# A change to a kernel

A Trainium2 kernel in raw Bass for eight cores. Each change is traced through the code before it is run; then its result is given, and at the end why.

## The inputs

From the reference program:

~~~python
D_MODEL = 1024
BATCH = 4
SEQ = 4096
DEPTH = 1
D_MIX = D_MODEL
W_A = D_MIX // 2
W_B = D_MIX - W_A
CHUNK = 128
HEADS_A = 8
DH_A = W_A // HEADS_A
SPATIAL_INIT_STD = 0.02
S5_GROUP = 16
S5_GROUPS = W_B // S5_GROUP
S5_STATE = 64
DT_MIN = 1e-3
DT_MAX = 1e-1
N_EXPERT_GROUPS = 4
EXPERTS_PER_GROUP = 8
TOP_K = 2
D_EXPERT = 256
PLE_DIM = 256
EPS = 1e-6
kernel_name = "hymba_gmlp_s5_hmoe_block"
def setup_inputs(seed: int = 0) -> dict:
    key = jax.random.key(seed)
    ks = iter(jax.random.split(key, 40))
    L, D = DEPTH, D_MODEL
    G, P, C = S5_GROUPS, S5_STATE, S5_GROUP
    NG, EPG, F = N_EXPERT_GROUPS, EXPERTS_PER_GROUP, D_EXPERT
    nrm = lambda shape, std: jax.random.normal(next(ks), shape, jnp.float32) * std
    gain = lambda shape: 1.0 + nrm(shape, 0.02)
    n_idx = jnp.arange(P, dtype=jnp.float32)
    return {
        "x": nrm((BATCH, SEQ, D), 1.0),
        "p": nrm((L, BATCH, SEQ, PLE_DIM), 1.0),
        "norm1": gain((L, D)),
        "w_in": nrm((L, D, 2 * W_A + W_B), D ** -0.5),
        "sgu_norm": gain((L, W_A)),
        "w_spatial": nrm((L, HEADS_A, CHUNK, CHUNK), SPATIAL_INIT_STD),
        "b_spatial": gain((L, HEADS_A, CHUNK)),
        "a_re": -0.5 + nrm((L, G, P), 0.01),
        "a_im": math.pi * n_idx[None, None, :] + nrm((L, G, P), 0.01),
        "log_dt": jax.random.uniform(next(ks), (L, G), jnp.float32, math.log(DT_MIN), math.log(DT_MAX)),
        "b_re": nrm((L, G, P, C), (2 * C) ** -0.5),
        "b_im": nrm((L, G, P, C), (2 * C) ** -0.5),
        "c_re": nrm((L, G, C, P), (2 * P) ** -0.5),
        "c_im": nrm((L, G, C, P), (2 * P) ** -0.5),
        "d_skip": nrm((L, W_B), 1.0),
        "w_glu": nrm((L, W_B, 2 * W_B), W_B ** -0.5),
        "b_glu": nrm((L, 2 * W_B), 0.02),
        "out_norm_a": gain((L, W_A)),
        "out_norm_b": gain((L, W_B)),
        "w_out": nrm((L, D_MIX, D), D_MIX ** -0.5),
        "norm2": gain((L, D)),
        "w_coarse": nrm((L, D, NG), D ** -0.5),
        "b_coarse": nrm((L, NG), 0.01),
        "w_fine": nrm((L, NG, D, EPG), D ** -0.5),
        "b_fine": nrm((L, NG, EPG), 0.01),
        "w_gate_e": nrm((L, NG, EPG, D, F), D ** -0.5),
        "w_up_e": nrm((L, NG, EPG, D, F), D ** -0.5),
        "w_down_e": nrm((L, NG, EPG, F, D), F ** -0.5),
        "norm3": gain((L, D)),
        "w_ple_gate": nrm((L, D, D), D ** -0.5),
        "w_ple_proj": nrm((L, PLE_DIM, D), PLE_DIM ** -0.5),
        "final_norm": gain((D,)),
    }
~~~

## The kernel

This version passes the check below. Parts that the changes do not touch are left out, as marked.

~~~python
import math
import numpy as np
import ml_dtypes
from contextlib import ExitStack
import concourse.bass as bass
import concourse.mybir as mybir
from concourse.bass_utils import run_bass_kernel_spmd
F32 = mybir.dt.float32
BF16 = mybir.dt.bfloat16
I32 = mybir.dt.int32
# ... lines 11 to 21 stand in the diff
GELU = AF.Gelu_apprx_tanh
def _is_psum_key(k):
    if isinstance(k, tuple):
# ... lines 25 to 31 stand in the diff
        self.keys = tuple(keys) if isinstance(keys, (list, tuple)) else (keys,)
    def __getitem__(self, idx):
        return V(self.ap[idx], self.keys)
    def rk(self, *keys):
        return V(self.ap, keys)
    def re(self, pattern, **kw):
        return V(self.ap.rearrange(pattern, **kw), self.keys)
    def bc(self, shape):
# ... lines 40 to 45 stand in the diff
        self.ops = []
        self.es = ExitStack()
# ... lines 48 to 53 stand in the diff
        self.dmas_since_barrier = []
# ... lines 55 to 61 stand in the diff
        name = f"p{self.uid}"
        t = (es or self.es).enter_context(self.nc.psum_tensor(name, list(shape), dtype))
        return V(t[:], key or name)
    def _s(self, k):
        s = self.st.get(k)
        if s is None:
            s = self.st[k] = {"w": [], "r": [], "war": []}
        return s
    def add(self, eng, fn, reads=(), writes=(), pwrites=(), is_dma=False, extra_deps=(), cls=None):
        op = Op()
        op.eng = eng
        op.fn = fn
        op.signal = False
# ... lines 75 to 80 stand in the diff
            deps.update(s["w"])
            if _is_psum_key(k):
                for r_ in s["r"]:
                    if self.ops[r_].eng != eng:
                        deps.add(r_)
            s["r"].append(op.idx)
        for k in writes:
            s = self._s(k)
            deps.update(s["r"])
            deps.update(s["w"])
            deps.update(s["war"])
            s["w"] = [op.idx]
            s["r"] = []
            s["war"] = []
        for k in pwrites:
            s = self._s(k)
            if s["r"]:
                s["war"] = list(s["r"]) + list(s["w"])
                s["r"] = []
                s["w"] = []
            deps.update(s["war"])
            s["w"].append(op.idx)
        deps.discard(op.idx)
        if is_dma:
            cls = cls or ("sw" if eng == "pool" else "hw")
            base, cnt = DMA_CLS[cls]
            k = self.cls_n.get(cls, 0)
            self.cls_n[cls] = k + 1
# ... lines 109 to 115 stand in the diff
        op.deps = deps
        self.ops.append(op)
        return op
    def barrier(self):
        deps = set(self.last.values()) | set(self.dmas_since_barrier)
# ... lines 121 to 123 left out
        self.st = {k: v for k, v in self.st.items() if k in self.keep}
    def emit(self, final_wait_keys=()):
        nc = self.nc
        self.add("sp", None, reads=final_wait_keys)
# ... lines 128 to 142 left out
        sems = {e: self.es.enter_context(nc.semaphore(f"sem_{e}")) for e in engs}
        dsem = [self.es.enter_context(nc.semaphore(f"dsem{i}")) for i in range(N_DMA_SEMS)]
# ... lines 145 to 151 stand in the diff
                    if dop.is_dma:
                        key = ("d", dop.slot)
                        val = dop.target
                    else:
# ... lines 156 to 158 left out
                        val = dop.seq
                    if val > need.get(key, 0):
                        need[key] = val
                if op.is_dma:
                    key = ("d", op.slot)
                    val = op.target - 16
                    if val > need.get(key, 0):
                        need[key] = val
                for key, val in need.items():
                    if waited.get(key, 0) >= val:
                        continue
                    waited[key] = val
# ... lines 171 to 182 stand in the diff
                run("pe", e)
            @block.scalar
            def _(e):
                run("act", e)
            @block.vector
            def _(e):
# ... lines 189 to 194 stand in the diff
                run("sp", e)
        self.es.close()
    def _rw(self, out, ins, pw):
        reads = []
# ... lines 199 to 203 left out
        return dict(reads=reads, writes=list(out.keys))
# ... lines 205 to 207 left out
    def tt(self, out, a, b, op, eng="dve", pw=False):
        self.add(eng, lambda e: e.tensor_tensor(out=out.ap, in0=a.ap, in1=b.ap, op=op), **self._rw(out, (a, b), pw))
    def ts(self, out, a, s1, op0, s2=None, op1=None, eng="dve", pw=False):
        kw = {}
        if op1 is not None:
            kw["op1"] = op1
        self.add(eng, lambda e: e.tensor_scalar(out=out.ap, in0=a.ap, scalar1=self._a(s1), scalar2=self._a(s2), op0=op0, **kw),
                 **self._rw(out, (a, s1, s2), pw))
    def stt(self, out, a, s, b, op0, op1, pw=False):
        self.add("dve", lambda e: e.scalar_tensor_tensor(out=out.ap, in0=a.ap, scalar=self._a(s), in1=b.ap, op0=op0, op1=op1),
                 **self._rw(out, (a, s, b), pw))
    def actf(self, out, a, func, scale=None, bias=None, accum=None, pw=False):
        kw = {}
        if scale is not None:
            kw["scale"] = self._a(scale)
        if bias is not None:
            kw["bias"] = self._a(bias)
        rw = self._rw(out, (a, scale, bias), pw)
        if accum is not None:
            kw["accum_out"] = accum.ap
            rw.setdefault("writes", [])
            rw["writes"] = list(rw["writes"]) + list(accum.keys)
        self.add("act", lambda e: e.activation(out=out.ap, in_=a.ap, func=func, **kw), **rw)
    def cp(self, out, a, eng="dve", pw=False):
        if eng == "act":
            self.add("act", lambda e: e.copy(out=out.ap, in_=a.ap), **self._rw(out, (a,), pw))
        else:
            self.add(eng, lambda e: e.tensor_copy(out=out.ap, in_=a.ap), **self._rw(out, (a,), pw))
    def mm(self, out, lhsT, rhs, start, stop):
        self.add("pe", lambda e: e.matmul(out.ap, lhsT=lhsT.ap, rhs=rhs.ap, start=start, stop=stop),
                 reads=list(lhsT.keys) + list(rhs.keys), pwrites=list(out.keys))
    def tr(self, out, a, ident):
        self.add("pe", lambda e: e.transpose(out=out.ap, in_=a.ap, identity=ident.ap),
                 reads=list(a.keys) + list(ident.keys), pwrites=list(out.keys))
    def scan(self, out, d0, d1, init):
        self.add("dve", lambda e: e.tensor_tensor_scan(out=out.ap, data0=d0.ap, data1=d1.ap, initial=self._a(init),
                                                        op0=ALU.mult, op1=ALU.add),
                 **self._rw(out, (d0, d1, init), True))
    def recip(self, out, a):
        self.add("dve", lambda e: e.reciprocal(out=out.ap, in_=a.ap), **self._rw(out, (a,), False))
    def dma(self, out, a, q="sp", pw=False, cls=None, **kw):
        oap = self._a(out)
        iap = self._a(a)
        rd = list(a.keys) if isinstance(a, V) else []
# ... lines 252 to 278 stand in the diff
    I = {}
    def din(name, shape, dt=F32):
        I[name] = nc.dram_tensor(name, list(shape), dt, kind="ExternalInput").ap()
# ... lines 282 to 288 stand in the diff
    din("are", [128, 16]); din("aim", [128, 16]); din("ldt", [128, 16])
    din("bre", [128, 256]); din("bim", [128, 256]); din("cre", [128, 256]); din("cim", [128, 256])
# ... lines 291 to 317 stand in the diff
    P.add("dve", lambda e: e.memset(nhalf.ap, -0.5), writes=["nhalf"])
    def rstd_from_ss(ss, n, tmp, out):
        P.ts(tmp, ss, 1.0 / n, ALU.mult, s2=EPS, op1=ALU.add, eng="pool")
        P.tt(out, tmp, nhalf, ALU.pow, eng="pool")
    def norm_tm(src, dst_bf, scratch, ss, tmp, rstd, lo_bf=None, xf=None):
        P.actf(scratch, src, AF.Square, accum=ss)
        rstd_from_ss(ss, 1024, tmp, rstd)
        if lo_bf is None:
            P.stt(dst_bf, src, rstd, gbc, ALU.mult, ALU.mult)
        else:
# ... lines 328 to 335 stand in the diff
    rho = P.tile([128, 16], F32, "rho", es=es_a)
    Rr = P.tile([128, 16, NSEG], F32, "Rr", es=es_a); Ri = P.tile([128, 16, NSEG], F32, "Ri", es=es_a)
    QTp = P.tile([128, 32, 2, 128], BF16, "QTp", es=es_a)
    MT = P.tile([128, 32, 128], BF16, "MT", es=es_a)
    PT = P.tile([128, 16, 2, 128], BF16, "PT", es=es_a)
# ... lines 341 to 347 stand in the diff
    P.dma(are, I["are"]); P.dma(aim, I["aim"]); P.dma(ldt, I["ldt"])
    bre = sm([128, 16, 16]); bim = sm([128, 16, 16]); cre = sm([128, 16, 16]); cim = sm([128, 16, 16])
# ... lines 350 to 363 left out
    def newt(shape=(128, 16)):
# ... lines 365 to 369 left out
        P.tt(orr, t1, t2, ALU.subtract, pw=True); P.tt(oi, t3, t4, ALU.add, pw=True)
# ... lines 371 to 400 left out
    cc = [1.0] + [(-1.0) ** k / math.factorial(2 * k) for k in range(1, 8)]
# ... lines 402 to 408 left out
    for _ in range(4):
# ... lines 410 to 428 left out
        sh = (128, 16, n)
# ... lines 430 to 449 left out
        sh = (128, 16, n)
# ... lines 451 to 469 left out
    with ExitStack() as es_sp:
# ... lines 471 to 480 left out
        for q2 in range(8):
            pt_ = ps_t[q2 % 2]
            for k_ in range(2):
                gp = q2 * 2 + k_
                for ri, pn in ((0, PNr), (1, PNi)):
                    P.tr(pt_[:, 2 * k_ + ri, :], pn[:, gp].re("p i c -> p (i c)"), ident)
# ... lines 487 to 502 stand in the diff
    T1 = P.tile([128, 8, NSEG], F32, "T1", es=es_a); T2 = P.tile([128, 8, NSEG], F32, "T2", es=es_a)
    TA = P.tile([128, 8, NSEG], F32, "TA", es=es_a); TB = P.tile([128, 8, NSEG], F32, "TB", es=es_a)
# ... lines 505 to 525 left out
    es_ps = ExitStack()
# ... lines 527 to 535 left out
    def A_front(blk):
        main = blk >= 2
        src = I["x"] if main else I["xprev"]
        t0 = (blk % 2) * 1024
        zb = Zb2[blk % 2]; ub = Ub2[blk % 2]
        for half in range(2):
            for tl in range(4):
# ... lines 543 to 549 stand in the diff
                P.actf(xnb[tl], xs_, AF.Copy, scale=srs[k])
            for rnd in range(2):
                for dq in range(4):
                    dc = rnd * 4 + dq
                    for tl in range(4):
                        P.tr(psN_q(dq)[:, tl * 128:(tl + 1) * 128], xnb[tl][:, dc * 128:(dc + 1) * 128], identb)
                for dq in range(4):
                    dc = rnd * 4 + dq
# ... lines 558 to 573 left out
    def A_level1(blk, halves=(0, 1)):
# ... lines 575 to 612 left out
    def A_out(blk, part):
        t0 = (blk % 2) * 1024
# ... lines 615 to 658 left out
        for ct in range(4):
# ... lines 660 to 662 left out
            dst = mixTb[:, ct, t0:t0 + 1024].re("p (c j) -> p j c", j=8)
# ... lines 664 to 676 left out
    A_out(2, 1)
    A_out(3, 0)
# ... lines 679 to 687 stand in the diff
    P.dma(Winv, I["w_in"][:, 512:1024].rearrange("(c p) f -> p c f", p=128), q="pool")
    Wout = P.tile([128, 8, 1024], BF16, "Wout", es=es_b)
# ... lines 690 to 700 left out
    def ring(n, shape, dt, name):
# ... lines 702 to 712 left out
    es_ps = ExitStack()
# ... lines 714 to 727 left out
        for dc in range(8):
# ... lines 729 to 732 left out
        for dc in range(8):
            P.mm(psU[t % 2], xnTt[t % 2][:, dc, :], Winu[:, dc, :], dc == 0, dc == 7)
        for dc in range(8):
# ... lines 736 to 743 left out
        for hh in range(8):
# ... lines 745 to 757 left out
    def b_s7(t):
        cols = slice(t * 128, (t + 1) * 128)
        for hh in range(2):
            o = psD[:, hh * 512:(hh + 1) * 512]
            for kk in range(8):
                lhs = mTa[t % 2][:, kk, :] if kk < 4 else mixTb[:, kk - 4, cols]
                P.mm(o, lhs, Wout[:, kk, hh * 512:(hh + 1) * 512], kk == 0, kk == 7)
        P.tt(h_tm[:, t, :].rk(("h", t)), xsb2[t % 2], psD, ALU.add)
# ... lines 766 to 789 stand in the diff
    P.cp(wrh, wrf); P.tt(wrl, wrf, wrh, ALU.subtract)
    def ringn(n, shape, dt, name):
# ... lines 792 to 798 left out
    es_ps = ExitStack()
# ... lines 800 to 805 left out
        P.actf(sq2, hk2(t), AF.Square, accum=ss2[t % 3])
# ... lines 807 to 813 left out
        for dc in range(8):
            P.tr(psH[t % 2][:, dc, :], xhi[t % 3][:, dc * 128:(dc + 1) * 128], identb)
        for dc in range(8):
# ... lines 817 to 820 left out
    def n_s3(t):
        terms = []
        for dc in range(8):
            terms += [(hiTt[t % 2][:, dc, :], wrh[:, dc, :]), (hiTt[t % 2][:, dc, :], wrl[:, dc, :]), (loTt[t % 2][:, dc, :], wrh[:, dc, :])]
        for n_, (l_, r_) in enumerate(terms):
            P.mm(psLG[t % 2][:, 0:36], l_, r_, n_ == 0, n_ == len(terms) - 1)
        P.tt(logit[:, t, :], psLG[t % 2][:, 0:36], br_bc, ALU.add, pw=True)
# ... lines 828 to 842 stand in the diff
    ones32 = rt([128, 32])
    P.add("pool", lambda e: e.memset(ones32.ap, 1.0), writes=list(ones32.keys))
# ... lines 845 to 859 left out
    SGE = (128, 16, 4, 8)
    msk = rt(list(SGE)); P.tt(msk, logit[:, :, 4:36].re("p t (g e) -> p t g e", g=4), ohg.us(3).bc(SGE), ALU.mult)
# ... lines 862 to 878 left out
    P.tt(wts[:, 1, :], wts[:, 0, :], q, ALU.mult, pw=True)
    es_ps = ExitStack()
# ... lines 881 to 887 stand in the diff
    MAGIC2 = 12582912.0
# ... lines 889 to 978 stand in the diff
    def ring3(n, shape, dt, name):
        return [P.tile(shape, dt, f"{name}{i}", es=es_3) for i in range(n)]
# ... lines 981 to 989 left out
    es_ps = ExitStack()
    psT3 = P.ptile([128, 8, 128], BF16, "psT3", es=es_ps)
    psP3 = P.ptile([128, 8, 128], BF16, "psP3", es=es_ps)
    psGt = [P.ptile([128, 1024], F32, f"psGt{i}", es=es_ps) for i in range(2)]
    psPp = P.ptile([128, 1024], F32, "psPp", es=es_ps)
# ... lines 995 to 1005 stand in the diff
        P.actf(sq3, hk_(t), AF.Square, accum=ss3[0][t % NS3])
        rstd_from_ss(ss3[0][t % NS3], 1024, st3[0][t % NS3], sr3[0][t % NS3])
# ... lines 1008 to 1010 left out
        for dc in range(8):
# ... lines 1012 to 1018 left out
        for hh in range(2):
            for dc in range(8):
                P.mm(psGt[t % 2][:, hh * 512:(hh + 1) * 512], x3T[t % 2][:, dc, :], Wpg[:, dc, hh * 512:(hh + 1) * 512], dc == 0, dc == 7)
        for hh in range(2):
# ... lines 1023 to 1029 left out
        P.actf(sq3, hk_(t), AF.Square, accum=ss3[1][t % NS3])
        rstd_from_ss(ss3[1][t % NS3], 1024, st3[1][t % NS3], sr3[1][t % NS3])
    def c_s5(t):
        P.stt(ost[t % 2], hk_(t), sr3[1][t % NS3], gbc2, ALU.mult, ALU.mult)
        P.dma(out_d[t * 128:(t + 1) * 128, :], ost[t % 2])
# ... lines 1035 to 1041 stand in the diff
    c = {}
    c["ident"] = np.eye(128, dtype=np.float32)
    s = np.arange(128)
    c["maskS"] = (s[:, None] <= s[None, :]).astype(np.float32)
    i_of = s // 16
    c["maskM"] = (i_of[None, :] >= i_of[:, None]).astype(np.float32)
# ... lines 1048 to 1056 stand in the diff
    return np.ascontiguousarray(a.reshape(16, 2, 64).transpose(1, 2, 0).reshape(128, 16))
def _pgc(a):
    return np.ascontiguousarray(a.reshape(16, 2, 64, 16).transpose(1, 2, 0, 3).reshape(128, 256))
def make_in_maps(inputs):
    f = lambda k: np.asarray(inputs[k], dtype=np.float32)
    x = f("x"); p = f("p")[0]
    shared = _host_consts()
# ... lines 1064 to 1072 stand in the diff
    gv[0] = f("norm1")[0]; gv[1] = f("norm2")[0]; gv[2] = f("norm3")[0]; gv[3] = f("final_norm")
    gv[4, :512] = f("out_norm_a")[0]; gv[4, 512:] = f("out_norm_b")[0]
# ... lines 1075 to 1107 left out
~~~

## The check

Each version is built for the chip and then run in the instruction-level simulator with its race detector on. The run must end, and the outputs must be finite and agree with the reference within bounds. A version can fail by a data race, a semaphore race, a deadlock, NaN or inf, wrong values, a read of memory that it has not written, or a refusal by the build. The simulator fills memory that was never written with NaN and refuses most reads of bytes that still belong to an earlier tile.

## Change 1, to the kernel above

~~~diff
--- before.py
+++ after.py
@@ -11,11 +11,15 @@
 AF = mybir.ActivationFunctionType
 ALU = mybir.AluOpType
 SAME_ENG_WAIT = True
-N_DMA_SEMS = 44
-DMA_CLS = {"hw": (0, 12), "sw": (12, 12), "cast": (24, 8), "wld": (32, 4), "gat": (36, 4), "yst": (40, 4)}
+N_DMA_SEMS = 60
+DMA_CLS = {"hw": (0, 12), "sw": (12, 8), "w0": (20, 8), "wl": (28, 8), "gat": (36, 4), "sct": (40, 4), "out": (44, 8), "xgat": (52, 2), "xsct": (54, 2), "xwl": (56, 2)}
 NO_HALO = False
 NE = 32
-NCHUNK = 63
+NB = 8
+NCOL = 152
+NTAIL = 24
+BASE = 16512
+TOP = 229344
 WSZ = 128 * 6144
 EPS = 1e-6
 NTOK = 2048
@@ -25,7 +29,7 @@
         k = k[0]
     return isinstance(k, str) and k.startswith("ps")
 class Op:
-    __slots__ = ("eng", "fn", "deps", "signal", "seq", "is_dma", "slot", "target", "idx")
+    __slots__ = ("eng", "fn", "deps", "signal", "seq", "is_dma", "slot", "target", "idx", "blk")
 class V:
     def __init__(self, ap, keys):
         self.ap = ap
@@ -40,6 +44,18 @@
         return V(self.ap.broadcast_to(list(shape)), self.keys)
     def us(self, d):
         return V(self.ap.unsqueeze(d), self.keys)
+class Mem:
+    def __init__(self, lo, hi):
+        self.cur = lo
+        self.hi = hi
+    def take(self, shape, dtype):
+        n = 4 if dtype in (F32, I32) else 2
+        for d in shape[1:]:
+            n *= d
+        off = self.cur
+        self.cur = off + (n + 31) // 32 * 32
+        assert self.cur <= self.hi, (shape, self.cur, self.hi)
+        return off
 class Prog:
     def __init__(self, nc):
         self.nc = nc
@@ -48,6 +64,10 @@
         self.st = {}
         self.dma_uses = [0] * N_DMA_SEMS
         self.cls_n = {}
+        self.mem = None
+        self.blk = None
+        self.flags = {}
+        self.bounds = {}
         self.keep = set()
         self.uid = 0
         self.last = {}
@@ -55,7 +75,7 @@
     def tile(self, shape, dtype, key=None, es=None):
         self.uid += 1
         name = f"t{self.uid}"
-        t = (es or self.es).enter_context(self.nc.sbuf_tensor(name, list(shape), dtype))
+        t = self.nc.alloc_sbuf_tensor_at(name, list(shape), dtype, offset=(es or self.mem).take(shape, dtype))
         return V(t[:], key or name)
     def ptile(self, shape, dtype, key=None, es=None):
         self.uid += 1
@@ -75,6 +95,7 @@
         op.seq = 0
         op.is_dma = is_dma
         op.idx = len(self.ops)
+        op.blk = self.blk
         deps = set(extra_deps)
         for k in reads:
             s = self._s(k)
@@ -109,7 +130,7 @@
             op.slot = base + k % cnt
             self.dma_uses[op.slot] += 1
             op.target = 16 * self.dma_uses[op.slot]
-            if cls != "cast":
+            if cls != "w0":
                 self.dmas_since_barrier.append(op.idx)
         elif fn is not None:
             self.last[eng] = op.idx
@@ -145,7 +166,7 @@
         streams = {e: [op for op in ops if op.eng == e] for e in engs}
         def run(eng_name, eng):
             waited = {}
-            for op in streams[eng_name]:
+            def one(op):
                 need = {}
                 for d in op.deps:
                     dop = ops[d]
@@ -171,12 +192,55 @@
                     sem = dsem[key[1]] if key[0] == "d" else sems[key[1]]
                     eng.wait_ge(sem, val)
                 if op.fn is None:
-                    continue
+                    return
                 ins = op.fn(eng)
                 if op.is_dma:
                     ins.then_inc(dsem[op.slot], 16)
                 elif op.signal:
                     ins.then_inc(sems[op.eng], 1)
+            st = streams[eng_name]
+            pos = 0
+            done_seq = 0
+            done_dma = {}
+            def note(op):
+                nonlocal done_seq
+                if op.is_dma:
+                    done_dma[op.slot] = op.target
+                elif op.signal:
+                    done_seq = op.seq
+            while pos < len(st):
+                if st[pos].blk is None:
+                    one(st[pos])
+                    note(st[pos])
+                    pos += 1
+                    continue
+                blk = st[pos].blk
+                end = pos
+                while end < len(st) and st[end].blk == blk:
+                    end += 1
+                group = st[pos:end]
+                pos = end
+                seq0, dma0 = done_seq, dict(done_dma)
+                kept = dict(waited)
+                with eng.register(f"flag_{eng_name}_{blk}") as r:
+                    eng.reg_load(r, self.flags[blk].ap)
+                    v = bass.RuntimeValue.of_register_unchecked(r, min_val=0, max_val=4096)
+                    with eng.If(v):
+                        for op in group:
+                            one(op)
+                            note(op)
+                    with eng.Else():
+                        own = sum(1 for o in group if o.signal and not o.is_dma)
+                        if own:
+                            if seq0:
+                                eng.wait_ge(sems[eng_name], seq0)
+                            eng.sem_inc(sems[eng_name], own)
+                        for k in sorted({o.slot for o in group if o.is_dma}):
+                            if dma0.get(k, 0):
+                                eng.wait_ge(dsem[k], dma0[k])
+                            eng.sem_inc(dsem[k], 16 * sum(1 for o in group if o.is_dma and o.slot == k))
+                waited.clear()
+                waited.update(kept)
         with nc.Block() as block:
             @block.tensor
             def _(e):
@@ -189,6 +253,9 @@
                 run("dve", e)
             @block.gpsimd
             def _(e):
+                for most in (NTOK - 1, 2 * NTOK - 1):
+                    self.bounds[most] = e.alloc_register(f"bound{most}")
+                    e.reg_mov(self.bounds[most], most)
                 run("pool", e)
             @block.sync
             def _(e):
@@ -252,27 +319,21 @@
         wk = list(out.keys) if isinstance(out, V) else ["OUT"]
         which = dict(pwrites=wk) if (pw or not isinstance(out, V)) else dict(writes=wk)
         self.add(q, lambda e: e.dma_start(out=oap, in_=iap, **kw), reads=rd, is_dma=True, cls=cls, **which)
-    def gather(self, out, table, idx, cls="gat"):
+    def gather(self, out, table, idx, most, cls="gat"):
         self.add("pool", lambda e: e.indirect_dma_start(out=out.ap, out_offset=None, in_=table.ap,
-                                                        in_offset=bass.IndirectOffsetOnAxis(ap=idx.ap, axis=0)),
+                                                        in_offset=bass.IndirectOffsetOnAxis(ap=idx.ap, axis=0),
+                                                        bounds_check=self.bounds[most], oob_is_err=False),
                  reads=list(table.keys) + list(idx.keys), writes=list(out.keys), is_dma=True, cls=cls)
-    def dma_at(self, out, table, sel, size, most, q="sp", cls="wld"):
-        self.uid += 1
-        rname = f"sel{self.uid}"
-        def fn(e):
-            with e.register(rname) as r:
-                e.reg_load(r, sel.ap)
-                v = bass.RuntimeValue.of_register_unchecked(r, min_val=0, max_val=most)
-                ins = e.dma_start(out=out.ap, in_=table.ap[bass.ds(v, size)].rearrange("(p n) -> p n", p=128))
-                e.free_register(e.get_value_cache().lookup(v * 2).val)
-            return ins
-        self.add(q, fn, reads=list(table.keys) + list(sel.keys), writes=list(out.keys), is_dma=True, cls=cls)
-def pipeline(nt, stages):
+    def scatter(self, table, idx, a, most, cls="sct"):
+        self.add("pool", lambda e: e.indirect_dma_start(out=table.ap, out_offset=bass.IndirectOffsetOnAxis(ap=idx.ap, axis=0),
+                                                        in_=a.ap, in_offset=None, bounds_check=self.bounds[most], oob_is_err=False),
+                 reads=list(a.keys) + list(idx.keys), pwrites=list(table.keys), is_dma=True, cls=cls)
+def pipeline(nt, stages, t0=0):
     ns = len(stages)
-    for step in range(nt + ns - 1):
+    for step in range(nt - t0 + ns - 1):
         for s_ in reversed(range(ns)):
-            t = step - s_
-            if 0 <= t < nt:
+            t = t0 + step - s_
+            if t0 <= t < nt:
                 stages[s_](t)
 def build_program(nc):
     P = Prog(nc)
@@ -282,7 +343,7 @@
     din("x", [NTOK, 1024]); din("xprev", [NTOK, 1024]); din("p", [NTOK, 256])
     din("w_in", [1024, 1536]); din("w_glu", [512, 1024]); din("w_out", [1024, 1024])
     din("w_pg", [1024, 1024]); din("w_pp", [256, 1024])
-    din("wg", [32, 1024, 256]); din("wu", [32, 1024, 256]); din("wd", [32, 256, 1024])
+    din("wall", [NE * WSZ])
     din("wr", [1024, 36]); din("br", [1, 36])
     din("gvec", [6, 1024])
     din("bsp", [128, 512]); din("wsT", [8, 128, 128]); din("maskS", [128, 128]); din("gT", [128, 8])
@@ -291,27 +352,29 @@
     din("maskM", [128, 128]); din("hmask", [128, 2])
     din("bglu", [1, 1024]); din("ident", [128, 128]); din("cst", [128, 384])
     out_d = nc.dram_tensor("out", [NTOK, 1024], F32, kind="ExternalOutput").ap()
-    wbf_t = nc.dram_tensor("wbf", [NE * WSZ], BF16, kind="Internal").ap()
     xnd = V(nc.dram_tensor("xnd", [NTOK, 1024], BF16, kind="Internal").ap(), "xnd")
-    yd_t = nc.dram_tensor("yd", [NCHUNK * 128, 1024], F32, kind="Internal").ap()
-    wkeys = [("wbf", e) for e in range(NE)]
-    P.keep = set(wkeys)
-    casts = []
-    for e in range(NE):
-        casts.append((e, 0, 2048, 8, I["wg"][e].rearrange("(c p) f -> p c f", p=128)))
-        casts.append((e, 2048, 4096, 8, I["wu"][e].rearrange("(c p) f -> p c f", p=128)))
-        casts.append((e, 4096, 6144, 2, I["wd"][e].rearrange("(c p) f -> p c f", p=128)))
-    def cast_next(n):
-        for _ in range(n):
-            if casts:
-                e, c0, c1, cc, src = casts.pop(0)
-                P.dma(V(wbf_t[e * WSZ:(e + 1) * WSZ].rearrange("(p n) -> p n", p=128)[:, c0:c1].rearrange("p (c f) -> p c f", c=cc), ("wbf", e)), src, q="pool", pw=True, cls="cast")
+    yd = V(nc.dram_tensor("yd", [2 * NTOK, 1024], F32, kind="Internal").ap(), "yd")
+    P.mem = Mem(BASE, TOP)
     ident = P.tile([128, 128], F32, "ident")
     identb = P.tile([128, 128], BF16, "identb")
     P.dma(ident, I["ident"])
     P.cp(identb, ident)
     gbc = P.tile([128, 1024], F32, "gbc")
-    mixTb = P.tile([128, 4, NTOK], BF16, "mixTb")
+    mixTb = P.tile([128, 4, NTOK], BF16, "mixTb", es=Mem(TOP - 16384, TOP))
+    HLO = P.mem.cur + 32
+    es_t = Mem(HLO + 65536, TOP)
+    wts = P.tile([128, 2, 16], F32, "wts", es=es_t)
+    gidx = P.tile([128, NCOL], I32, "gidx", es=es_t)
+    sidx = P.tile([128, NCOL], I32, "sidx", es=es_t)
+    fl = P.tile([1, 32], I32, "fl", es=es_t)
+    tfl = P.tile([1, 1], I32, "tfl", es=es_t)
+    tend = P.tile([128, 32], F32, "tend", es=es_t)
+    pcol = P.tile([128, 1], F32, "pcol", es=es_t)
+    tsrc = P.tile([1, 32], I32, "tsrc", es=es_t)
+    for e_ in range(NE):
+        P.flags[("x", e_)] = fl[:, e_:e_ + 1]
+    P.flags["tail"] = tfl
+    HEND = es_t.cur
     def load_gain(row, n=1024, col0=0):
         P.dma(gbc[:, 0:n], I["gvec"][row:row + 1, col0:col0 + n].partition_broadcast(128).rearrange("p a n -> p (a n)"))
     nhalf = P.tile([128, 1], F32, "nhalf")
@@ -328,8 +391,7 @@
             P.stt(xf, src, rstd, gbc, ALU.mult, ALU.mult)
             P.cp(dst_bf, xf, eng="act")
             P.tt(lo_bf, xf, dst_bf, ALU.subtract)
-    es_p1 = ExitStack()
-    es_a = ExitStack()
+    es_a = Mem(HLO, TOP - 16384)
     sm = lambda shape, key=None, dt=F32: P.tile(shape, dt, key, es=es_a)
     NSEG = 64
     NCH = 128
@@ -341,7 +403,7 @@
     Wins = P.tile([128, 8, 512], BF16, "Wins", es=es_a)
     P.dma(Wins, I["w_in"][:, 1024:1536].rearrange("(c p) f -> p c f", p=128), q="pool")
     gT1 = P.tile([128, 8], F32, "gT1", es=es_a); P.dma(gT1, I["gT"])
-    es_s = ExitStack()
+    es_s = Mem(es_a.cur, es_a.hi)
     sm = lambda shape, key=None, dt=F32: P.tile(shape, dt, key, es=es_s)
     hmask = sm([128, 2], "hmask"); P.dma(hmask, I["hmask"])
     are = sm([128, 16]); aim = sm([128, 16]); ldt = sm([128, 16])
@@ -487,16 +549,14 @@
             P.cp(PT[:, q2 * 2:(q2 + 1) * 2].re("p a b c -> p (a b) c"), pt_, eng="act", pw=True)
         P.barrier()
     P.barrier()
-    es_s.close()
     Wglu = P.tile([128, 4, 1024], BF16, "Wglu", es=es_a)
     P.dma(Wglu, I["w_glu"].rearrange("(c p) f -> p c f", p=128), q="pool")
     bglu_bc = P.tile([128, 1024], F32, "bglu_bc", es=es_a)
     P.dma(bglu_bc, I["bglu"].partition_broadcast(128).rearrange("p a n -> p (a n)"))
-    dsk_bc = P.tile([128, 512], F32, "dsk_bc", es=es_a)
+    dsk_bc = gbc[:, 0:512].rk("gbcA")
     P.dma(dsk_bc, I["gvec"][5:6, 512:1024].partition_broadcast(128).rearrange("p a n -> p (a n)"))
-    gob_bc = P.tile([128, 512], F32, "gob_bc", es=es_a)
+    gob_bc = gbc[:, 512:1024].rk("gbcB")
     P.dma(gob_bc, I["gvec"][4:5, 512:1024].partition_broadcast(128).rearrange("p a n -> p (a n)"))
-    load_gain(0)
     xT_blk = P.tile([128, 8, 1024], BF16, "xTblk", es=es_a)
     Zb2 = [P.tile([128, 32, 8, 16], BF16, f"Zb{i}", es=es_a) for i in range(2)]
     Ub2 = [P.tile([128, 32, 128], BF16, f"Ub{i}", es=es_a) for i in range(2)]
@@ -543,7 +603,6 @@
                 tt_i = half * 4 + tl
                 xs_ = xst[tt_i % 2]
                 P.dma(xs_, src[t0 + tt_i * 128: t0 + (tt_i + 1) * 128, :])
-                cast_next(3)
                 k = tt_i % 2
                 P.actf(sq_scr, xs_, AF.Square, accum=sst[k])
                 rstd_from_ss(sst[k], 1024, stmp[k], srs[k])
@@ -679,9 +738,9 @@
     A_out(3, 1)
     P.barrier()
     es_ps.close()
-    es_a.close()
-    h_tm = P.tile([128, 16, 1024], F32, "h")
-    es_b = ExitStack()
+    h_tm = P.tile([128, 16, 1024], F32, "h", es=Mem(HLO, HEND))
+    load_gain(0)
+    es_b = Mem(HEND, TOP - 16384)
     Winuv = P.tile([128, 8, 1024], BF16, "Winuv", es=es_b)
     Winu = Winuv[:, :, 0:512].rk("Winu"); Winv = Winuv[:, :, 512:1024].rk("Winv")
     P.dma(Winu, I["w_in"][:, 0:512].rearrange("(c p) f -> p c f", p=128), q="pool")
@@ -766,24 +825,24 @@
     pipeline(16, [b_s0, b_s1, b_s1b, b_s2, b_s3, b_s4, b_s5, b_s6, b_s6b, b_s7])
     P.barrier()
     es_ps.close()
-    es_b.close()
-    es_p1.close()
-    Wpg = P.tile([128, 8, 1024], BF16, "Wpg")
-    Wpp = P.tile([128, 2, 1024], BF16, "Wpp")
-    yidx = P.tile([128, 2, 16], I32, "yidx")
-    wts = P.tile([128, 2, 16], F32, "wts")
-    es_m = ExitStack()
+    ring = P.tile([128, NB * 6144], BF16, "ring", es=Mem(HEND, TOP))
+    RLO = HEND + NB * 12288
+    es_m = Mem(RLO, TOP)
+    P.keep = {("W", k) for k in range(NB)}
+    def wload(e_):
+        k = e_ % NB
+        P.dma(ring[:, k * 6144:(k + 1) * 6144].rk(("W", k)), I["wall"][e_ * WSZ:(e_ + 1) * WSZ].rearrange("(p n) -> p n", p=128),
+              q="pool", cls=("w0" if e_ < NB else "wl"), max_dma_last_dim=8192)
+    for e_ in range(NB):
+        wload(e_)
     load_gain(1)
-    br_bc = P.tile([128, 36], F32, "br_bc", es=es_m)
+    es_n = Mem(RLO, TOP)
+    br_bc = P.tile([128, 36], F32, "br_bc", es=es_n)
     P.dma(br_bc, I["br"].partition_broadcast(128).rearrange("p a n -> p (a n)"))
-    cst = P.tile([128, 384], F32, "cst", es=es_m)
+    cst = P.tile([128, 384], F32, "cst", es=es_n)
     P.dma(cst, I["cst"])
-    P.dma(Wpg, I["w_pg"].rearrange("(c p) f -> p c f", p=128), q="pool")
-    P.dma(Wpp, I["w_pp"].rearrange("(c p) f -> p c f", p=128), q="pool")
-    logit = P.tile([128, 16, 36], F32, "logit", es=es_m)
-    eid = P.tile([1, 64], I32, "eid", es=es_m)
-    idx = P.tile([128, 64], I32, "idx", es=es_m)
-    es_n = ExitStack()
+    logit = P.tile([128, 16, 36], F32, "logit", es=es_n)
+    es_r = Mem(es_n.cur, TOP)
     wrf = P.tile([128, 8, 36], F32, "wrf", es=es_n)
     P.dma(wrf, I["wr"].rearrange("(c p) f -> p c f", p=128))
     wrh = P.tile([128, 8, 36], BF16, "wrh", es=es_n); wrl = P.tile([128, 8, 36], BF16, "wrl", es=es_n)
@@ -828,15 +887,14 @@
     pipeline(16, [n_s0, n_s1, n_s2, n_s2b, n_s3])
     P.barrier()
     es_ps.close()
-    es_n.close()
-    es_r = ExitStack()
     rt = lambda shape, dt=F32: P.tile(shape, dt, None, es=es_r)
     AXX = mybir.AxisListType.X
     def reduce_x(out, in_, op):
         P.add("dve", lambda e: e.tensor_reduce(out=out.ap, in_=in_.ap, axis=AXX, op=op),
               reads=list(in_.keys), writes=list(out.keys))
-    d4 = cst[:, 0:4]; d8 = cst[:, 4:12]; tcol = cst[:, 12:28]; pcol = cst[:, 28:29]
-    io64 = cst[:, 32:96]; io128 = cst[:, 96:224]; lneg_f = cst[:, 224:352]
+    d4 = cst[:, 0:4]; d8 = cst[:, 4:12]
+    io152 = cst[:, 32:32 + NCOL]; io128 = cst[:, 32:160]; lneg_f = cst[:, 224:352]; e256 = cst[:, 352:384]; rowv = cst[:, 192:224]
+    P.cp(pcol, cst[:, 32 + NCOL:33 + NCOL])
     lneg = rt([128, 128], BF16); P.cp(lneg, lneg_f, eng="act")
     onesb = rt([128, 128], BF16)
     P.add("pool", lambda e: e.memset(onesb.ap, 1.0), writes=list(onesb.keys))
@@ -881,7 +939,6 @@
     psRank = P.ptile([128, 512], F32, "psRank", es=es_ps)
     psNe = P.ptile([128, 512], F32, "psNe", es=es_ps)
     psIdx = P.ptile([128, 512], F32, "psIdx", es=es_ps)
-    psEid = P.ptile([128, 512], F32, "psEid", es=es_ps)
     P.mm(psNe[:, 0:32], onesb, cum[:, 15, :], True, True)
     P.mm(psRank, lneg, Mb.re("p t e -> p (t e)"), True, False)
     P.mm(psRank, onesb, cum.re("p t e -> p (t e)"), False, True)
@@ -889,90 +946,157 @@
     HB = 63.5 / 128
     na = rt([128, 32]); P.ts(na, psNe[:, 0:32], 1.0 / 128, ALU.mult, s2=HB, op1=ALU.add)
     nb = rt([128, 32]); P.ts(nb, na, MAGIC2, ALU.add)
-    nch = rt([128, 32]); P.ts(nch, nb, -MAGIC2, ALU.add)
-    cend = rt([128, 32]); P.scan(cend, ones32, nch, 0.0)
-    cb = rt([128, 32]); P.tt(cb, cend, nch, ALU.subtract)
-    sb_ = rt([128, 32]); P.ts(sb_, cb, 128.0, ALU.mult)
-    eqc = rt([128, 32]); P.ts(eqc, cend, pcol, ALU.is_le)
-    ecol = rt([128, 1]); reduce_x(ecol, eqc, ALU.add)
-    ecolb = rt([128, 1], BF16); P.ts(ecolb, ecol, float(NE - 1), ALU.min)
-    P.mm(psEid[0:1, 0:128], ecolb, identb, True, True)
-    P.ts(eid, psEid[0:1, 0:64], float(WSZ), ALU.mult)
-    slots = rt([128, 16, 32]); P.tt(slots, psRank.re("p (t e) -> p t e", t=16), sb_.us(1).bc((128, 16, 32)), ALU.add)
+    tnum = rt([128, 32]); P.ts(tnum, nb, -MAGIC2 - 4.0, ALU.add, s2=0.0, op1=ALU.max)
+    P.scan(tend, ones32, tnum, 0.0)
+    tb = rt([128, 32]); P.tt(tb, tend, tnum, ALU.subtract)
+    P.stt(tb, tb, 128.0, e256, ALU.mult, ALU.subtract)
+    adj = rt([128, 32]); P.ts(adj, tb, 7680.0, ALU.add)
+    P.ts(fl, psNe[0:1, 0:32], -256.0, ALU.add, s2=0.0, op1=ALU.max)
+    P.cp(tfl, tend[0:1, 31:32])
+    S32 = (128, 16, 32)
+    rank = psRank.re("p (t e) -> p t e", t=16)
+    slots = rt([128, 16, 32]); P.tt(slots, rank, e256.us(1).bc(S32), ALU.add)
+    lv2 = rt([128, 16, 32]); P.stt(lv2, rank, 511.5, adj.us(1).bc(S32), ALU.is_ge, ALU.mult)
+    lv1 = msk.re("p t g e -> p t (g e)"); P.ts(lv1, rank, 255.5, ALU.is_ge, s2=7936.0, op1=ALU.mult)
+    P.tt(slots, slots, lv2, ALU.add); P.tt(slots, slots, lv1, ALU.add)
     slot = rt([128, 2, 16])
     for k, Mk in enumerate((M1, M2)):
         Mf = Mk.re("p t g e -> p t (g e)")
         P.tt(Mf, Mf, slots, ALU.mult)
-        red = rt([128, 16]); reduce_x(red, Mf, ALU.add)
-        P.cp(slot[:, k, :], red, pw=True)
-    P.cp(yidx, slot)
+        reduce_x(slot[:, k, :], Mf, ALU.add)
     ha = rt([128, 32]); P.ts(ha, slot.re("p k t -> p (k t)"), 1.0 / 128, ALU.mult, s2=-HB, op1=ALU.add)
     hb = rt([128, 32]); P.ts(hb, ha, MAGIC2, ALU.add)
     hi_ = rt([128, 32]); P.ts(hi_, hb, -MAGIC2, ALU.add)
     lo_ = rt([128, 32]); P.stt(lo_, hi_, -128.0, slot.re("p k t -> p (k t)"), ALU.mult, ALU.add)
-    OHlo = rt([128, 32, 128], BF16)
-    OHhi = rt([128, 32, 64], BF16)
-    RH = rt([128, 32, 128], BF16)
+    OHlo = [rt([128, 8, 128]) for _ in range(2)]
+    RH = [rt([128, 8, NCOL]) for _ in range(2)]
     for qd in range(4):
-        js = slice(qd * 8, (qd + 1) * 8)
-        sh = (128, 8, 64)
-        P.tt(OHhi[:, js, :].rk(("OHhi", qd)), hi_[:, js].us(2).bc(sh), io64.us(1).bc(sh), ALU.is_equal)
-        P.ts(RH[:, js, 0:64].rk(("RH", qd)), OHhi[:, js, :].rk(("OHhi", qd)), pcol, ALU.mult, pw=True)
-        tv = tcol[:, (qd % 2) * 8:(qd % 2) * 8 + 8]
-        P.tt(RH[:, js, 64:128].rk(("RH", qd)), OHhi[:, js, :].rk(("OHhi", qd)), tv.us(2).bc(sh), ALU.mult, pw=True)
+        ol, rh = OHlo[qd % 2], RH[qd % 2]
         sh = (128, 8, 128)
-        P.tt(OHlo[:, js, :].rk(("OHlo", qd)), lo_[:, js].us(2).bc(sh), io128.us(1).bc(sh), ALU.is_equal)
-        for j in range(qd * 8, qd * 8 + 8):
-            P.mm(psIdx[:, 0:128], OHlo[:, j, :].rk(("OHlo", qd)), RH[:, j, :].rk(("RH", qd)), j == 0, j == 31)
-    tid = rt([128, 64]); P.cp(tid, psIdx[:, 0:64])
-    P.stt(idx, psIdx[:, 64:128], 128.0, tid, ALU.mult, ALU.add)
+        P.tt(ol, lo_[:, qd * 8:(qd + 1) * 8].us(2).bc(sh), io128.us(1).bc(sh), ALU.is_equal)
+        for jj in range(8):
+            j = qd * 8 + jj
+            P.ts(rh[:, jj, :], io152, hi_[:, j:j + 1], ALU.is_equal, s2=rowv[:, j:j + 1], op1=ALU.mult, pw=True)
+        for jj in range(8):
+            j = qd * 8 + jj
+            P.mm(psIdx[:, 0:NCOL], ol[:, jj, :], rh[:, jj, :], j == 0, j == 31)
+    emp = rt([128, NCOL]); P.ts(emp, psIdx[:, 0:NCOL], 0.0, ALU.is_equal, s2=16384.0, op1=ALU.mult)
+    row = rt([128, NCOL]); P.stt(row, psIdx[:, 0:NCOL], -1.0, emp, ALU.add, ALU.add)
+    P.cp(sidx, row, eng="act")
+    P.ts(emp, row, float(NTOK) - 0.5, ALU.is_gt, s2=-float(NTOK), op1=ALU.mult)
+    P.tt(gidx, row, emp, ALU.add)
     P.barrier()
     es_ps.close()
-    es_r.close()
-    NB = 6
-    Wx = [P.tile([128, 6144], BF16, f"Wx{i}", es=es_m) for i in range(NB)]
-    xg = [P.tile([128, 1024], BF16, f"xg{i}", es=es_m) for i in range(4)]
-    xgT = [P.tile([128, 8, 128], BF16, f"xgT{i}", es=es_m) for i in range(2)]
-    gsb = [P.tile([128, 256], BF16, f"gsb{i}", es=es_m) for i in range(2)]
-    he = [P.tile([128, 256], BF16, f"he{i}", es=es_m) for i in range(2)]
-    heT = [P.tile([128, 2, 128], BF16, f"heT{i}", es=es_m) for i in range(2)]
-    ysb = [P.tile([128, 1024], F32, f"ysb{i}", es=es_m) for i in range(2)]
+    def ringm(n, shape, dt, name):
+        return [P.tile(shape, dt, f"{name}{i}", es=es_m) for i in range(n)]
+    NXG = 6
+    xg = ringm(NXG, [128, 1024], BF16, "xg")
+    xgT = ringm(2, [128, 8, 128], BF16, "xgT")
+    gsb = ringm(2, [128, 256], BF16, "gsb")
+    he = ringm(2, [128, 256], BF16, "he")
+    heT = ringm(2, [128, 2, 128], BF16, "heT")
+    ysb = ringm(3, [128, 1024], F32, "ysb")
+    xgX = ringm(2, [128, 1024], BF16, "xgX")
+    heX = ringm(2, [128, 256], BF16, "heX")
+    heTX = ringm(2, [128, 2, 128], BF16, "heTX")
     es_ps = ExitStack()
     psXg = [P.ptile([128, 8, 128], BF16, f"psXg{i}", es=es_ps) for i in range(2)]
     psGU = [P.ptile([128, 512], F32, f"psGU{i}", es=es_ps) for i in range(2)]
     psHT = [P.ptile([128, 8, 128], BF16, f"psHT{i}", es=es_ps) for i in range(2)]
     psY = [P.ptile([128, 512], F32, f"psY{i}", es=es_ps) for i in range(2)]
-    wbf = V(wbf_t, wkeys)
-    def m_w(i):
-        P.dma_at(Wx[i % NB], wbf, eid[:, i:i + 1], WSZ, (NE - 1) * WSZ)
-        P.gather(xg[i % 4], xnd, idx[:, i:i + 1])
-    def m_t(i):
+    for t_ in xg + xgX:
+        P.add("pool", lambda e, t_=t_: e.memset(t_.ap, 0.0), writes=list(t_.keys))
+    def c_t(src, dst, b):
         for dc in range(8):
-            P.tr(psXg[i % 2][:, dc, :], xg[i % 4][:, dc * 128:(dc + 1) * 128], identb)
-        P.cp(xgT[i % 2], psXg[i % 2])
-    def m_u(i):
-        w = Wx[i % NB]
+            P.tr(psXg[b][:, dc, :], src[:, dc * 128:(dc + 1) * 128], identb)
+        P.cp(dst, psXg[b])
+    def c_u(k, xT_, dst, b):
+        w = ring[:, k * 6144:k * 6144 + 4096].rk(("W", k)).re("p (a c f) -> p a c f", a=2, c=8)
         for dc in range(8):
-            rhs = w[:, 0:4096].re("p (a c f) -> p a c f", a=2, c=8)[:, :, dc, :]
-            P.mm(psGU[i % 2].re("p (a f) -> p a f", a=2), xgT[i % 2][:, dc, :], rhs, dc == 0, dc == 7)
-        P.actf(gsb[i % 2], psGU[i % 2][:, 0:256], AF.Silu)
-        P.tt(he[i % 2], gsb[i % 2], psGU[i % 2][:, 256:512], ALU.mult)
-    def m_h(i):
+            P.mm(psGU[b].re("p (a f) -> p a f", a=2), xT_[:, dc, :], w[:, :, dc, :], dc == 0, dc == 7)
+        P.actf(gsb[b], psGU[b][:, 0:256], AF.Silu)
+        P.tt(dst, gsb[b], psGU[b][:, 256:512], ALU.mult)
+    def c_h(src, dst, b):
         for ft in range(2):
-            P.tr(psHT[i % 2][:, ft, :], he[i % 2][:, ft * 128:(ft + 1) * 128], identb)
-        P.cp(heT[i % 2], psHT[i % 2][:, 0:2, :], eng="act")
-    def m_d(i):
-        w = Wx[i % NB][:, 4096:6144].re("p (c f) -> p c f", c=2)
+            P.tr(psHT[b][:, ft, :], src[:, ft * 128:(ft + 1) * 128], identb)
+        P.cp(dst, psHT[b][:, 0:2, :], eng="act")
+    def c_d(k, hT_, y_):
+        w = ring[:, k * 6144 + 4096:(k + 1) * 6144].rk(("W", k))
         for hh in range(2):
             for ft in range(2):
-                P.mm(psY[hh], heT[i % 2][:, ft, :], w[:, ft, hh * 512:(hh + 1) * 512], ft == 0, ft == 1)
-            P.cp(ysb[i % 2][:, hh * 512:(hh + 1) * 512], psY[hh], eng=("dve" if hh == 0 else "act"), pw=True)
-        P.dma(V(yd_t[i * 128:(i + 1) * 128, :], "yd"), ysb[i % 2], pw=True, cls="yst")
-    pipeline(NCHUNK, [m_w, lambda i: None, m_t, m_u, m_h, m_d])
+                c0 = ft * 1024 + hh * 512
+                P.mm(psY[hh], hT_[:, ft, :], w[:, c0:c0 + 512], ft == 0, ft == 1)
+            P.cp(y_[:, hh * 512:(hh + 1) * 512], psY[hh], eng=("dve" if hh == 0 else "act"), pw=True)
+    def extra(e_, cols, blk, k, gcls, scls):
+        P.blk = blk
+        n_ = range(len(cols))
+        for b in n_:
+            P.gather(xgX[b], xnd, gidx[:, cols[b]:cols[b] + 1], NTOK - 1, cls=gcls)
+        for b in n_:
+            c_t(xgX[b], xgT_x[b], b)
+        for b in n_:
+            c_u(k, xgT_x[b], heX[b], b)
+        for b in n_:
+            c_h(heX[b], heTX[b], b)
+        for b in n_:
+            c_d(k, heTX[b], ysb[b])
+            P.scatter(yd, sidx[:, cols[b]:cols[b] + 1], ysb[b], 2 * NTOK - 1, cls=scls)
+        P.blk = None
+    xgT_x = ringm(2, [128, 8, 128], BF16, "xgTX")
+    Wpg = ring[:, 0:8192].re("p (c f) -> p c f", c=8).rk("Wpg")
+    Wpp = ring[:, 8192:10240].re("p (c f) -> p c f", c=2).rk("Wpp")
+    def m_w(i):
+        P.gather(xg[i % NXG], xnd, gidx[:, i:i + 1], NTOK - 1)
+    def m_t(i):
+        c_t(xg[i % NXG], xgT[i % 2], i % 2)
+    def m_u(i):
+        c_u((i // 2) % NB, xgT[i % 2], he[i % 2], i % 2)
+    def m_h(i):
+        c_h(he[i % 2], heT[i % 2], i % 2)
+    def m_d(i):
+        e_ = i // 2
+        c_d(e_ % NB, heT[i % 2], ysb[i % 3])
+        P.scatter(yd, sidx[:, i:i + 1], ysb[i % 3], 2 * NTOK - 1)
+        if i % 2 == 1:
+            extra(e_, [64 + 2 * e_, 65 + 2 * e_], ("x", e_), e_ % NB, "xgat", "xsct")
+            if e_ + NB < NE:
+                wload(e_ + NB)
+    nop = lambda i: None
+    pipeline(64, [m_w, nop, nop, nop, m_t, m_u, m_h, m_d])
+    P.blk = "tail"
+    tcol = P.tile([128, 1], F32, "tcol", es=es_m)
+    tcolb = P.tile([128, 1], BF16, "tcolb", es=es_m)
+    tcm = P.tile([128, 32], F32, "tcm", es=es_m)
+    P.ts(tcm, tend, pcol, ALU.is_le)
+    P.add("dve", lambda e: e.tensor_reduce(out=tcol.ap, in_=tcm.ap, axis=mybir.AxisListType.X, op=ALU.add),
+          reads=list(tcm.keys), writes=list(tcol.keys))
+    P.ts(tcolb, tcol, float(NE - 1), ALU.min)
+    P.mm(psY[0][0:1, 0:32], tcolb, identb[:, 0:32], True, True)
+    P.ts(tsrc, psY[0][0:1, 0:32], float(WSZ), ALU.mult)
+    def tload(i):
+        k = i % 2
+        def fn(e):
+            with e.register(f"tl{i}") as r:
+                e.reg_load(r, tsrc.ap[0:1, i:i + 1])
+                v = bass.RuntimeValue.of_register_unchecked(r, min_val=0, max_val=(NE - 1) * WSZ)
+                ins = e.dma_start(out=ring.ap[:, k * 6144:(k + 1) * 6144], in_=I["wall"][bass.ds(v, WSZ)].rearrange("(p n) -> p n", p=128),
+                                  max_dma_last_dim=8192)
+                got = e.get_value_cache().lookup(v * 4)
+                if got is not None:
+                    e.free_register(got.val)
+            return ins
+        P.add("pool", fn, reads=list(tsrc.keys), writes=[("W", k)], is_dma=True, cls="xwl")
+    for i in range(NTAIL):
+        tload(i)
+        extra(None, [128 + i], "tail", i % 2, "xgat", "xsct")
+        P.blk = "tail"
+    P.blk = None
+    P.keep = set()
+    P.dma(Wpg.rk("Wpg", ("W", 0), ("W", 1)), I["w_pg"].rearrange("(c p) f -> p c f", p=128), q="pool")
+    P.dma(Wpp.rk("Wpp", ("W", 1)), I["w_pp"].rearrange("(c p) f -> p c f", p=128), q="pool")
     P.barrier()
     es_ps.close()
-    es_m.close()
-    es_3 = ExitStack()
+    es_3 = Mem(HEND + 20480, TOP)
     load_gain(2)
     gbc2 = P.tile([128, 1024], F32, "gbc2", es=es_3)
     P.dma(gbc2, I["gvec"][3:4, :].partition_broadcast(128).rearrange("p a n -> p (a n)"))
@@ -995,11 +1119,10 @@
     def hk_(t):
         return h_tm[:, t, :].rk(("h", t))
     ygs = [ring3(2, [128, 1024], F32, f"yg{k}_") for k in range(2)]
-    yd = V(yd_t, "yd")
     def c_sg(t):
         P.dma(pst[t % 3], I["p"][t * 128:(t + 1) * 128, :])
         for k in range(2):
-            P.gather(ygs[k][t % 2], yd, yidx[:, k, t:t + 1])
+            P.dma(ygs[k][t % 2], V(yd.ap[k * NTOK + t * 128:k * NTOK + (t + 1) * 128, :], "yd"))
     def c_s0(t):
         for k in range(2):
             P.stt(hk_(t), ygs[k][t % 2], wts[:, k, t:t + 1], hk_(t), ALU.mult, ALU.add)
@@ -1035,7 +1158,6 @@
     pipeline(16, [c_sg, c_s0, c_s1, c_s1b, c_s2, c_s3, c_s4, c_s5])
     P.barrier()
     es_ps.close()
-    es_3.close()
     P.emit(final_wait_keys=["OUT"])
     return nc
 def _host_consts():
@@ -1048,9 +1170,11 @@
     hm = np.zeros((128, 2), np.float32); hm[:64, 0] = 1; hm[64:, 1] = 1
     c["hmask"] = hm
     cst = np.zeros((128, 384), np.float32)
-    cst[:, 0:4] = np.arange(4, 0, -1); cst[:, 4:12] = np.arange(8, 0, -1); cst[:, 12:28] = np.arange(16)
-    cst[:, 28] = s; cst[:, 32:96] = np.arange(64); cst[:, 96:224] = np.arange(128)
+    cst[:, 0:4] = np.arange(4, 0, -1); cst[:, 4:12] = np.arange(8, 0, -1)
+    cst[:, 32:184] = np.arange(152); cst[:, 184] = s
+    cst[:, 192:224] = np.arange(32)[None, :] * 128 + s[:, None] + 1
     cst[:, 224:352] = np.where(s[:, None] >= s[None, :], -1.0, 0.0)
+    cst[:, 352:384] = np.arange(32) * 256
     c["cst"] = cst
     return c
 def _pg(a):
@@ -1064,9 +1188,9 @@
     shared["w_in"] = np.ascontiguousarray(f("w_in")[0]); shared["w_glu"] = np.ascontiguousarray(f("w_glu")[0])
     shared["w_out"] = np.ascontiguousarray(f("w_out")[0]); shared["w_pg"] = np.ascontiguousarray(f("w_ple_gate")[0])
     shared["w_pp"] = np.ascontiguousarray(f("w_ple_proj")[0])
-    shared["wg"] = np.ascontiguousarray(f("w_gate_e")[0].reshape(32, 1024, 256))
-    shared["wu"] = np.ascontiguousarray(f("w_up_e")[0].reshape(32, 1024, 256))
-    shared["wd"] = np.ascontiguousarray(f("w_down_e")[0].reshape(32, 256, 1024))
+    lay = lambda a, c: a.reshape(32, c, 128, -1).transpose(0, 2, 1, 3).reshape(32, 128, -1)
+    shared["wall"] = np.ascontiguousarray(np.concatenate([lay(f("w_gate_e")[0].reshape(32, 1024, 256), 8),
+        lay(f("w_up_e")[0].reshape(32, 1024, 256), 8), lay(f("w_down_e")[0].reshape(32, 256, 1024), 2)], axis=2)).reshape(-1)
     shared["wr"] = np.ascontiguousarray(np.concatenate([f("w_coarse")[0]] + [f("w_fine")[0, g] for g in range(4)], axis=1))
     shared["br"] = np.ascontiguousarray(np.concatenate([f("b_coarse")[0], f("b_fine")[0].reshape(-1)])[None, :])
     gv = np.zeros((6, 1024), np.float32)
~~~

### Trace

**Step 1, the hunks in order.**
- Constants: 60 DMA semaphores, new classes `w0`, `wl`, `gat`, `sct`, `out`, `xgat`, `xsct`, `xwl`; NB=8, NCOL=152, NTAIL=24.
- `Mem` places SBUF tiles by hand from BASE 16512 to TOP 229344; `es_*` regions overlap by phase.
- `Op.blk`: `run` wraps ops of one block in `eng.If(flag)`, with an `Else` that adds the skipped increments.
- `gather`/`scatter` take bounds registers; `pipeline` gains `t0`.
- Inputs: one `wall` replaces three weight tensors and the cast copy; `yd` becomes 4096 rows.
- `gbc` halves hold the skip and gain rows in phase A; h sits at HLO, the ring at HEND.
- Routing: 64 base columns, 64 extra, 24 tail; new `slots`, `gidx`, `sidx`, `fl`, `tfl`, `tend`.
- MoE: ring of 8 weights, 3 `ysb`, `extra` blocks, a tail block; phase 3 reads `yd` with plain DMAs.

**Step 2, does the space fit?** ident 512 + identb 256 + gbc 4096 give a cursor of 21376, so HLO = 21408, and `nhalf` fills the 32-byte gap. `es_t` starts at 86944: 128+608+608+128+32+128+32+128 = 1792, so HEND = 88736. RLO = 88736 + 98304 = 187040, leaving 42304 bytes. `es_m`: xg 12288, xgT 4096, gsb 1024, he 1024, heT 1024, ysb 12288, xgX 4096, heX 1024, heTX 1024, xgTX 4096 make 41984; the three tail tiles add 192, giving 42176. It fits by 128 bytes. The rings of the router phase are left out, so their sum cannot be formed.

**Step 3, are overlapping tiles separated in time?** `es_r` starts at `es_n.cur` after `logit`, over `wrf` and its neighbours; `P.barrier()` stands between their last use and the first `rt` tile. The ring covers `es_b`, and a barrier precedes `wload`. `w0` loads are outside `dmas_since_barrier`, but `P.keep` retains the ("W", k) keys, so PE still waits for them. These close.

**Step 4, are flags written before `reg_load`?** `fl` and `tfl` are written by DVE before a `P.barrier()`, and the first block follows it. The barrier's inner lines are left out; its printed dependencies include every engine's last op. `tsrc` is loaded inside the tail by an op that lists it as a read. This closes as far as printed.

**Step 5, slot numbers.** The rank is zero-based (`lneg` subtracts the rows at or after its own). Rank 0: 256e, column 2e. Rank 256: 256e + 256 + 7936 = 8192 + 256e, column 64+2e, as `extra` expects. Rank 512 with tb = 0: 512 + 256e + 7936 + (7680 − 256e) = 16128, which is column 126, but the tail reads from column 128. Column 128 would need 7936. So the tail numbering is off by 256, but only for an expert with more than 512 rows. The mean is 4096/32 = 128 rows, so the given random inputs probably never reach it.

**Step 6, empty slots.** Empty `psIdx` gives row −1+16384 = 16383, beyond 4095, so the scatter drops it; `gidx` becomes 14335, beyond 2047, so the gather drops it. `xg` and `xgX` are zeroed by the pool memset first. No unwritten byte is read.

**Step 7, the Else counts.** For engine E with signalled compute ops in the block, Else waits `sems[E] >= seq0` and then adds `own`. So a consumer waiting on a skipped DVE op still learns that earlier signalled DVE work is done. For example, m_d(2)'s matmul into `psY` waits on extra(0)'s DVE and ACT copies; their Else incs come after m_d(1)'s copies. The compute chain holds.

For DMA slots the Else does:
`if dma0.get(k, 0): eng.wait_ge(dsem[k], dma0[k])`, then `eng.sem_inc(dsem[k], ...)`, for slots `{o.slot for o in group if o.is_dma}`. For an expert's block these are only 52 to 55 (`xgat`, `xsct`). Is there a dependency that passed through a blocked op and rested on another slot?

**Step 8, following `ysb[0]`.** `ysb` has 3 buffers, used as `ysb[i % 3]`, and `extra` uses `ysb[b]` with b = 0, 1.
- m_d(0): copies write `ysb[0]`; scatter(0), class `sct`, slot 40, target 16, reads it. State: r=[scatter0].
- m_d(1): the same with `ysb[1]` and slot 41. Then extra(0) is recorded.
- extra(0), b=0: its first copy is a `pwrite`. `if s["r"]: s["war"] = list(s["r"]) + list(s["w"])`, then r and w are emptied. The blocked copies depend on scatter0. The blocked scatter (slot 54) becomes r.
- m_d(3): its copy is a `pwrite`, so war becomes [blocked scatter] + [blocked copies]. scatter0 is gone from the key's state.

So m_d(3)'s DVE and ACT writes wait for slot 54 and for the blocked copies' counts, never for slot 40. When the block runs, that is enough: the blocked copies waited for slot 40. When fl[0] = 0, those waits stand inside the If and are skipped.

**Step 9, does anything else order scatter(0) before m_d(3)?**
- Pool Else: slot 54 has dma0 = 0, so it increments at once; `own` for pool is 0, as the group's pool ops are DMAs. It follows scatter(0) only in issue. Only the full 16 means that a DMA's data has all landed, as the Trainium skill's DMA page states; this increment's place behind scatter(0) in Pool's issue order does not prove scatter(0) complete.
- DVE Else waits only on DVE's own count, ACT Else on ACT's.
- Slot reuse: scatter(4) waits on slot 40, but pool issues it after m_d(3), and DVE does not wait for it.
- Gathers use slots 36 to 39 and wait on `xg` readers; `wload(8)` waits on PE readers and on slot 20. Neither waits on 40.
- `yd` takes pwrites with no reader until phase 3, so scatters do not wait on each other.
- m_d(3)'s matmuls depend on `heT`, the weights and `psY` readers only.

No wait connects them. A write to `ysb[0]` and the DMA read of the same bytes are unordered.

**Step 10, later trips.** m_d(1)/scatter(1) on `ysb[1]` meets m_d(4) in the same way. m_d(3)/scatter(3) on `ysb[0]`, then extra(1), then m_d(6): war again holds only blocked ops. In contrast `ysb[2]` is untouched by `extra`, so m_d(5) directly holds scatter(2), slot 42. The fault therefore recurs at two of the three buffers whenever a block is skipped. With about 128 rows per expert, fl = max(ne−256, 0) is zero for most.

**Step 11, other carried dependencies.** `xgX`, `heX`, `heTX` and `xgT_x` live only in blocks. `ring` reuse after a skip goes through PE, whose Else keeps its own order; `wload` still lists the outer PE readers as well. `Wpg` after a skipped tail has PE's Else count likewise. `yd`'s readers follow a barrier listing every `sct` DMA. Lines 128–142, where signals are set, are left out but belong to the earlier code, which has no `blk`.

**Step 12, forecast.** Ranked: the lost read-before-write order on `ysb[0]`/`ysb[1]` arises on the ordinary skipped path and is independent of timing for a detector that follows waits. The tail's 7680 needs an expert above 512 rows and would come later. Timing may leave the values right, as the scatter will often have finished. The expected first failure is the race detector reporting m_d(3)'s copy against scatter(0).

Verdict before the run: it fails with a data race (chance of passing: 13 in 100).

### Result

The version failed with a data race.

~~~text
RaceCondition: Single-core race (core 0)
WRITE(t366_383) without proper synchronization with prior op READ(t366_383) that updates dsem40 to 16, but this WRITE only waited on dsem40 >= 0. The prior op is SDMA packets on SWDGE queue 0 (qPoolDynamic) engines 0,1,2,3,4,5,6,7,8,9,10,11,12,13,14,15 (#20 on engine 0).
Prior Instruction I-16552 :  PL DMACopy out=[dt.float32@yd_set:[[1024, 4096], [1, 1024]]] in=[dt.float32@t366_383_set:[[1024, 128], [1, 1024]], dt.int32@t7_49_set:[[152, 128], [1, 1]], R[Pool_bound4095]] queue=qPoolDynamic mode=Copy oob_is_err=False cce_op=AluOpType.bypass single_packet=False ant_dge_precooked=False  update:S[dsem40]+=16
Current Instruction I-13940 : DVE TensorCopy out=[dt.float32@t366_383_set:[[1024, 128], [1, 512]]] in=[dt.float32@p381_set:[[512, 128], [1, 512]]]  update:S[sem_dve]++1
~~~

## Why change 1 failed

Another version passed the same check. Against the failing version (the hunks that bear on the fault; 3 others are left out):

~~~diff
--- before.py
+++ after.py
@@ -85,7 +85,12 @@
     def _s(self, k):
         s = self.st.get(k)
         if s is None:
-            s = self.st[k] = {"w": [], "r": [], "war": []}
+            s = self.st[k] = {"w": [], "r": [], "war": [], "pw": [], "pr": [], "blk": None}
+        if self.blk != s["blk"]:
+            if self.blk is not None:
+                s["pw"] = list(set(s["pw"] + s["w"]))
+                s["pr"] = list(set(s["pr"] + s["r"] + s["war"]))
+            s["blk"] = self.blk
         return s
     def add(self, eng, fn, reads=(), writes=(), pwrites=(), is_dma=False, extra_deps=(), cls=None):
         op = Op()
@@ -100,25 +105,34 @@
         for k in reads:
             s = self._s(k)
             deps.update(s["w"])
+            deps.update(s["pw"])
             if _is_psum_key(k):
-                for r_ in s["r"]:
+                for r_ in s["r"] + s["pr"]:
                     if self.ops[r_].eng != eng:
                         deps.add(r_)
             s["r"].append(op.idx)
         for k in writes:
             s = self._s(k)
-            deps.update(s["r"])
-            deps.update(s["w"])
-            deps.update(s["war"])
+            for part in ("r", "w", "war", "pr", "pw"):
+                deps.update(s[part])
             s["w"] = [op.idx]
             s["r"] = []
             s["war"] = []
+            if self.blk is None:
+                s["pr"] = []
+                s["pw"] = []
         for k in pwrites:
             s = self._s(k)
-            if s["r"]:
-                s["war"] = list(s["r"]) + list(s["w"])
+            if s["r"] or (self.blk is None and s["pr"]):
+                s["war"] = list(set(s["r"] + s["w"]))
                 s["r"] = []
                 s["w"] = []
+                if self.blk is None:
+                    s["war"] = list(set(s["war"] + s["pr"] + s["pw"]))
+                    s["pr"] = []
+                    s["pw"] = []
+            deps.update(s["pr"])
+            deps.update(s["pw"])
             deps.update(s["war"])
             s["w"].append(op.idx)
         deps.discard(op.idx)
~~~

`ysb[0]` is written by m_d(0) and read by its scatter, the first `sct` DMA: slot 40, target 16, as the message prints. Recording extra(0), the blocked copy into `ysb[0]` runs `s["war"] = list(s["r"]) + list(s["w"])`, and the blocked scatter (slot 54) becomes the only reader. When m_d(3) reuses the buffer (`ysb[i % 3]`), `war` holds blocked ops only.

If extra(0) is skipped, the only waits on slot 40 before m_d(3), those of its DVE and ACT copies, stand in the untaken `If`. Pool's `Else` increments slot 54 without waiting, as `dma0.get(k, 0)` is 0; DVE's `Else` waits only on DVE's own count. So m_d(3)'s copy may overwrite bytes scatter(0) still reads. The message names a DVE TensorCopy of 512 columns that "only waited on dsem40 >= 0". An executed extra(0) copy would have waited for 16 there, and the next DVE write to `ysb[0]` is m_d(3)'s.

The rule is the code's: a skipped op cannot carry an order for a slot that its engine on the skip path has waited for neither directly nor through another wait. The repair's `pr` and `pw` keep pre-block readers and writers, and outer pwrites merge them into `war`, so m_d(3) depends on scatter(0) directly. That is a cure. A chip could be harmed: the Trainium skill's DMA page gives only the full completion count as proof that a DMA is done.

The trace in hindsight. The forecast was right. Steps 8 and 9 decided it. Three steps hold a false sentence.

Step 1 lists `gat` among the new classes; the old `DMA_CLS` already has it at (36, 4).

Step 10: "recurs at two of the three buffers whenever a block is skipped". Between m_d(3) and m_d(6) come extra(1) and extra(2), and only extra(1)'s copy holds scatter(3). Skipping extra(2) alone therefore opens nothing on `ysb[0]`: extra(1) waited for scatter(3), and the `Else` waits on slot 54. With extra(1) and extra(2) both skipped, m_d(6)'s copy is unordered against scatter(3).

Step 11: "`xgX`, `heX`, `heTX` and `xgT_x` live only in blocks". Pool memsets `xgX` outside (`for t_ in xg + xgX`); with extra(0) skipped, extra(1)'s gather loses that order (not run). The printed hunks alone would keep it through `pw`.

Step 5's 7680 fault is not touched by the hunks printed from the passing version (3 are left out), and no run shown tests it; its "probably" is a guess. Steps 3, 4 and 11 lean on left-out lines. The result settles the `ysb[0]` doubt only.

To carry over. When instructions move under a runtime branch, check every dependency that passed through a skipped one: the order must still hold on the skip path, for example by a wait there for each semaphore the skipped op waited on, DMA slots included, or by later users keeping the older readers and writers.
